# A change to a kernel

A Trainium2 kernel in raw Bass. Each change is traced through the code before it is run; then its result is given, and at the end why.

## The inputs

From the reference program:

~~~python
D_MODEL = 2048
BATCH = 1
SEQ = 256
DEPTH = 1
DEC_BATCH = 8
DEC_SEQ = 4
PAST_LEN = 2048
PAGE_SIZE = 128
N_MEM = 256
D_MIX = D_MODEL
D_A = D_MIX // 4
D_B = D_MIX // 4
D_C = D_MIX // 2
CONV_A_WIDTH = 31
S5_GROUP = 16
S5_GROUPS = D_B // S5_GROUP
S5_STATE = 64
SSD_HEAD_DIM = 64
SSD_HEADS = D_C // SSD_HEAD_DIM
SSD_GROUPS = 2
SSD_HPG = SSD_HEADS // SSD_GROUPS
SSD_STATE = 128
SSD_CONV_WIDTH = 4
SSD_CHUNK = 128
D_XBC = D_C + 2 * SSD_GROUPS * SSD_STATE
D_IN = 2 * D_A + D_B + D_C + D_XBC + SSD_HEADS
IN_SPLITS = (D_A, 2 * D_A, 2 * D_A + D_B, 2 * D_A + D_B + D_C, 2 * D_A + D_B + D_C + D_XBC)
XA_HEADS = 4
XA_HEAD_DIM = D_MODEL // XA_HEADS
D_FF = 5504
FFN_CONV_WIDTH = 3
EPS = 1e-6
kernel_name = "hymba_style_conv_s5_ssd_hybrid_step"
~~~

The reference program's inputs, by name, type and shape:

~~~text
x_prompt: float32 [1, 256, 2048]
x_sample: float32 [8, 4, 2048]
mem_prompt: float32 [1, 256, 2048]
cache_mem_k: float32 [1, 8, 256, 4, 512]
cache_mem_v: float32 [1, 8, 256, 4, 512]
state_conv_a: float32 [1, 8, 30, 512]
state_s5_re: float32 [1, 8, 32, 64]
state_s5_im: float32 [1, 8, 32, 64]
state_conv_c: float32 [1, 8, 3, 1536]
state_ssd: float32 [1, 8, 16, 64, 128]
state_ffn_conv: float32 [1, 8, 2, 5504]
norm_mix_w: float32 [1, 2048]
w_in: float32 [1, 2048, 4112]
conv_a_w: float32 [1, 31, 512]
conv_a_b: float32 [1, 512]
ln_a_w: float32 [1, 512]
ln_a_b: float32 [1, 512]
s5_lam_re: float32 [1, 32, 64]
s5_lam_im: float32 [1, 32, 64]
s5_log_dt: float32 [1, 32]
s5_b_re: float32 [1, 32, 64, 16]
s5_b_im: float32 [1, 32, 64, 16]
s5_c_re: float32 [1, 32, 16, 64]
s5_c_im: float32 [1, 32, 16, 64]
s5_d: float32 [1, 512]
s5_glu_w: float32 [1, 512, 512]
s5_glu_b: float32 [1, 512]
conv_c_w: float32 [1, 4, 1536]
conv_c_b: float32 [1, 1536]
ssd_dt_bias: float32 [1, 16]
ssd_a_log: float32 [1, 16]
ssd_d: float32 [1, 16]
ssd_norm_w: float32 [1, 1024]
w_out: float32 [1, 2048, 2048]
norm_xa_w: float32 [1, 2048]
norm_mem_w: float32 [1, 2048]
xa_wq: float32 [1, 2048, 2048]
xa_wk: float32 [1, 2048, 2048]
xa_wv: float32 [1, 2048, 2048]
xa_wo: float32 [1, 2048, 2048]
norm_ffn_w: float32 [1, 2048]
ffn_w_gate: float32 [1, 2048, 5504]
ffn_w_up: float32 [1, 2048, 5504]
ffn_conv_w: float32 [1, 3, 5504]
ffn_conv_b: float32 [1, 5504]
ffn_w_down: float32 [1, 5504, 2048]
final_norm_w: float32 [2048]
~~~

## The kernel

This version passes the check below. Parts that the changes do not touch are left out, as marked.

~~~python
import math
from contextlib import ExitStack
import concourse.bass as bass
from concourse import mybir
F32 = mybir.dt.float32
F32R = mybir.dt.float32r
ALU = mybir.AluOpType
ACT = mybir.ActivationFunctionType
AX = mybir.AxisListType
P = 128
D = 2048
KT = D // P
NP, NB, NL = 256, 8, 4
NS = NB * NL
T = NP + NS
GW = 512
# ... lines 17 to 30 left out
XH, XD = 4, 512
# ... lines 32 to 42 left out
GROUP_DT = 8 * GW
SERIES = {
# ... lines 45 to 47 left out
    "act_mixers": (("conf_sq", 4), ("conf_s", 1), ("conf_silu", 4), ("cat_a_hi", 4), ("gate_s", 2),
                   ("cat_c_hi", 8), ("qm", 2), ("ps_exp", 1), ("pTm_a", 2), ("osum", 1), ("os_hi", 1)),
    "dve_setup": (("s5_arg", 2), ("theta", 1), ("bc_padded", 4), ("dt_read", 1), ("dt_dve", 3),
                  ("dt_rows", 1), ("u_done", 8), ("conv_a", 4), ("conv_c_taps", 12)),
    "dve_mixers": (("centred", 4), ("conf_read", 1), ("conf_scaled", 4), ("cat_a", 4), ("tok_read", 3),
                   ("gate_read", 2), ("gate_scaled", 8), ("cat_c", 8), ("qm_zero_v", 1), ("ps_max", 1),
                   ("ps_norm", 1), ("pTm_v", 2), ("os_lo", 1)),
    "dve_norms": (("hmix", 16), ("hxa", 16), ("hffn", 16), ("hfin", 8)),
    "pe_mixers": (("glu_mm", 4), ("ex_mm", 5), ("conf_mm", 2), ("mem_t", 8), ("ps_t", 1),
                  ("os_t", 1)),
}
PLACE = {}
for series, kinds in SERIES.items():
    before = 0
    for kind, count in kinds:
# ... lines 63 to 72 left out
    def link(self, ins):
        self.step(ins)
        self.sync()
def hymba_step(nc, I, O):
    ctx = ExitStack()
    sems = {}
    def S(name):
        name = PLACE.get(name, (name, 0))[0]
        if name not in sems:
            sems[name] = ctx.enter_context(nc.semaphore(name))
        return sems[name]
    def at(name, count):
        return S(name), count + PLACE.get(name, (name, 0))[1]
    def alloc(stack, name, shape, dt=F32):
        return stack.enter_context(nc.sbuf_tensor(name, shape, dt))
    with ctx:
# ... lines 89 to 103 left out
        xT = sb("xT", [P, KT, T])
        x_spill = nc.dram_tensor("x_spill", [P, KT, T], F32, kind="Internal").ap()
        ssq = sb("ssq", [P, T])
        sqt = sb("sqt", [P, T])
        rstd = sb("rstd", [P, T])
# ... lines 109 to 117 left out
        def col(base):
            return prm[:, base:base + 1]
        C_MIX, C_XA, C_MEM, C_FFN, C_FIN, C_CAB, C_LNW, C_LNB, C_S5D, C_GLB, C_SNW, C_CCB = \
# ... lines 121 to 134 left out
        hhi = sb("hhi", [P, KT, T], F32R)
        hlo = sb("hlo", [P, KT, T], F32R)
# ... lines 137 to 162 left out
        xc = alloc(mixers, "xc", [P, 12, T])
# ... lines 164 to 181 left out
        va = alloc(lev, "va", [P, 4, T])
# ... lines 183 to 222 left out
        osum = alloc(over, "osum", [P, XD])
# ... lines 224 to 271 left out
        B = [ctx.enter_context(nc.psum_tensor(f"bank{i}", [P, 512], F32)) for i in range(8)]
# ... lines 273 to 285 left out
        G_OUT, G_Q, G_O, G_FF = 0, 4, 8, 12
        FPAIRS = FF // GW
        FTAIL = (FF - FPAIRS * GW) // P
        NG_B = G_FF + 2 * FPAIRS + 2
        NB_DOWN = NG_B * 8
# ... lines 291 to 297 stand in the diff
        KQ = NB * 4
        N_IN_K = 3
        PV_AFTER = {3: (0,), 4: (1, 2), 5: (3,), 6: (4,), 7: (5, 6), 8: (7,)}
# ... lines 301 to 307 left out
        def slab_src(w, s, c0, width):
            return rows_of(w)[s][:, :, bass.ds(c0, width)] if not isinstance(c0, int) \
                else rows_of(w)[s][:, :, c0:c0 + width]
        def slab_dst(slot, width):
            return raw[:, slot, 0:2 * width].rearrange("p (k n) -> p k n", k=2)
        def wait_raw(eng, fill, slot):
            eng.wait_ge(*at(f"raw_loaded{slot}", 16 * (fill + 1)))
# ... lines 315 to 323 left out
        def wait_used_B(eng, g, r):
            if r < 0:
                g, r = g - 1, r + 8
            if isinstance(g, int) and g < 0:
# ... lines 328 to 342 left out
        def _(sp):
            for t in range(2):
                sp.dma_start(xtok[:, t, :], I["x_prompt"][0, t * P:(t + 1) * P, :]).then_inc(S("x_loaded"), 16)
            sp.dma_start(xtok[0:NS, 2, :], I["x_sample"].rearrange("b l d -> (b l) d")).then_inc(S("x_loaded"), 16)
            def first_states():
# ... lines 348 to 350 left out
                def hist_load(dst, src):
                    sp.dma_start(dst, src).then_inc(S("hist_loaded"), 16)
# ... lines 353 to 362 left out
                sp.dma_start(O["s_conv_a"][0][:, 0:HA - NL, :], I["state_conv_a"][0][:, NL:HA, :])\
                   .then_inc(S("st_conv_a_old"), 16)
            for g, cg_ in enumerate(GORDER):
                for s in range(8):
                    sl = 8 * g + s
                    wait_used_A(sp, sl - 4)
                    sp.dma_start(slab_dst(sl % 4, GW), slab_src(w_in, s, cg_ * GW, GW))\
                      .then_inc(S(f"raw_loaded{sl % 4}"), 16)
                    if sl == 3:
                        first_states()
                    if sl == 42:
                        sp.wait_ge(*at("s5_prod", 2 * SJ))
                        sp.dma_start(glu_w[:, :, :], I["s5_glu_w"][0].rearrange("(k p) n -> p k n", p=P))\
                          .then_inc(S("glu_loaded"), 16)
                    if sl in (44, 46):
                        t = (sl - 44) // 2
                        sp.dma_start(mtok[:, t, :], I["mem_prompt"][0, t * P:(t + 1) * P, :])\
                          .then_inc(S("mem_loaded"), 16)
            for g in range(8):
                w = I["xa_wk"][0] if g < 4 else I["xa_wv"][0]
                for s in range(8):
                    sl = NA + 8 * g + s
                    wait_used_A(sp, sl - 4)
                    sp.dma_start(slab_dst(sl % 4, GW), slab_src(w, s, (g % 4) * GW, GW))\
                      .then_inc(S(f"raw_loaded{sl % 4}"), 16)
            def split_group(w, g, c0, width=GW, between=None):
# ... lines 389 to 394 stand in the diff
                        wait_used_B(sp, g, s - 4)
                    else:
                        sp.wait_ge(*at("w_lo", 8 * g + (s - 3)))
                    sp.dma_start(slab_dst(s % 4, width), slab_src(w, s, c0, width))\
                      .then_inc(S(f"raw_loaded{s % 4}"), 16)
            def four_groups(w, g0):
                loop(sp, 4, lambda i: split_group(w, g0 + i, i * GW))
            k_rows = I["cache_mem_k"][0].rearrange("b (t p) h d -> b p t (h d)", p=P)
            v_rows = I["cache_mem_v"][0].rearrange("b (t p) h d -> b p t (h d)", p=P)
            four_groups(I["w_out"][0], G_OUT)
            def load_cache(c, t):
                sp.dma_start(cache(c)[:, t, :], (k_rows if c < NB else v_rows)[c % NB][:, t, :])\
                  .then_inc(S(f"kv_loaded{CACHE_SLOT[c]}"), 16)
            def early_cache(s):
                if s == 0:
                    sp.wait_ge(*at("cat_c", 8))
                    for i in range(2):
                        sp.wait_ge(*at(f"st_ssd{i}", 16 * 4))
# ... lines 413 to 418 left out
            split_group(I["xa_wq"][0], G_Q + 1, GW, between=third_cache)
            with sp.Fori(2, 4) as i:
                split_group(I["xa_wq"][0], G_Q + i, i * GW)
# ... lines 422 to 435 stand in the diff
                split_group(I["ffn_w_up"][0], G_FF + 1 + 2 * i, i * GW)
            loop(sp, FPAIRS, gate_up)
            split_group(I["ffn_w_gate"][0], G_FF + 2 * FPAIRS, FPAIRS * GW, FTAIL * P)
            split_group(I["ffn_w_up"][0], G_FF + 1 + 2 * FPAIRS, FPAIRS * GW, FTAIL * P)
            wd = I["ffn_w_down"][0].rearrange("(f p) n -> f p n", p=P)
            for half in range(2):
                c0 = half * DG * P
                def down(f, j):
                    sp.wait_ge(*at("w_lo", NB_DOWN + half * FT + f - 3))
                    slot = (NB_DOWN + half * FT + j) % 4
                    src = wd[f, :, c0:c0 + DG * P] if isinstance(f, int) \
                        else wd[bass.ds(f, 1), :, c0:c0 + DG * P].rearrange("a p n -> p (a n)")
                    sp.dma_start(raw[:, slot, :], src).then_inc(S(f"raw_loaded{slot}"), 16)
# ... lines 449 to 451 left out
                loop(sp, FT // 4, four)
                for j in range(FT % 4):
                    down(FT - FT % 4 + j, j)
            for n in range(4):
                for t in range(3):
                    w = P if t < 2 else NS
                    if t == 1:
                        sp.wait_ge(*at("y_read_d", n + 1))
                    else:
                        sp.wait_ge(*at("y_read_a", 2 * n + 1 + t // 2))
                    dst = O["y_prompt"][0, t * P:(t + 1) * P, n * 512:(n + 1) * 512] if t < 2 \
                        else O["y_sample"].rearrange("b l d -> (b l) d")[:, n * 512:(n + 1) * 512]
                    sp.dma_start(dst, yst[0:w, 3 * (n % 2) + t, :]).then_inc(S(f"st_y{n % 2}"), 16)
            for name, n in STORES.items():
                sp.wait_ge(*at(name, 16 * n))
        @block.gpsimd
        def _(pool):
# ... lines 469 to 574 left out
            for k in range(DG):
                pool.tensor_scalar(xT[:, k, :], xT[:, k, :], col(C_FIN + k), None, ALU.mult).then_inc(S("xw"), 1)
        @block.tensor
        def _(pe):
# ... lines 579 to 646 left out
            def conf_sum(name, src, bk):
# ... lines 648 to 650 left out
                q.then_inc(S("conf_mm"), 1)
            def export(r):
# ... lines 653 to 678 left out
                q.then_inc(S("ex_mm"), 1)
            def glu(m):
# ... lines 681 to 689 left out
                q.then_inc(S("glu_mm"), 1)
            def hook_in(x):
# ... lines 692 to 745 left out
                if x in (GLU_AT, GLU_AT + 1):
                    glu(2 * (x - GLU_AT))
                    glu(2 * (x - GLU_AT) + 1)
                if 0 <= x - EXPORT_AT < 5:
# ... lines 750 to 756 stand in the diff
            def mem_bank(pair):
                return B[4 + pair if pair < 4 else 6 + pair % 2]
            def turn_mem(pair):
# ... lines 760 to 762 left out
                elif pair == 2:
                    pe.wait_ge(*at("conf_read", 1))
# ... lines 765 to 770 left out
                q.then_inc(S("mem_t"), 1)
# ... lines 772 to 783 left out
            def token_rows(c):
                w = P if c < 2 else NS
                pe.wait_ge(*at("conv_c", 12))
# ... lines 787 to 980 left out
            def ready_cat(k):
                name, n = ("cat_a", k + 1) if k < 4 else ("cat_b", k - 3) if k < 8 else ("cat_c", k - 7)
# ... lines 983 to 986 left out
            four_groups(G_OUT, before_out, "x_out", ready_cat)
# ... lines 988 to 997 left out
            def p_turn(n):
                pe.wait_ge(*at("p_norm", n + 1))
                if n >= 2:
                    pe.wait_ge(*at("pT", n - 1))
                for t in range(MT):
# ... lines 1003 to 1019 stand in the diff
                    pe.wait_ge(*cache_loaded(b))
                for i in range(2):
# ... lines 1022 to 1041 left out
            def sample_values(b):
# ... lines 1043 to 1049 left out
                x.then_inc(S("pv_sample"), 1)
# ... lines 1051 to 1054 left out
            for q in range(KQ + 1):
# ... lines 1056 to 1060 left out
                if r == 2 and n >= 0:
                    if n > 0:
                        scores(n + 1)
                        p_values(n - 1)
                if r == 4 and n >= 0:
                    p_turn(n)
            for n in range(N_IN_K, 8 + 1):
                if n < 7:
                    scores(n + 1)
                if n < 8:
                    p_values(n - 1)
                if n == N_IN_K:
# ... lines 1073 to 1075 left out
                    x.then_inc(S("ps_t"), 1)
                if n < 8:
                    p_turn(n)
                for b in PV_AFTER[n]:
                    if b == 0:
# ... lines 1081 to 1093 stand in the diff
                pe.wait_ge(*at("ff_rows", 16 * 4))
                for i in range(2):
                    q = pe.transpose(B[5][:, i * 86:(i + 1) * 86], frow[:, i, :], ident[0:86, 0:86])
# ... lines 1097 to 1103 left out
            four_groups(G_O, never, "x_o", lambda k: ready_o(k) if k == 0 else None, ff_columns)
# ... lines 1105 to 1172 left out
        def _(sc_):
# ... lines 1174 to 1188 left out
            a(xsum[0:NS, 0, 2:3], xsum[0:NS, 0, 2:3], ACT.Sqrt).then_inc(S("norm_s"), 1)
# ... lines 1190 to 1205 left out
            sc_.dma_start(x_spill, xT[:, :, :]).then_inc(S("x_out_there"), 16)
# ... lines 1207 to 1248 left out
            def first_tap(dst, dst_s, src, src_s, w, b, name):
                a(dst, src, ACT.Identity, scale=w, bias=b).then_inc(S(name), 1)
                a(dst_s, src_s, ACT.Identity, scale=w, bias=b).then_inc(S(name), 1)
# ... lines 1252 to 1265 left out
            a(msum[:, 2:4], msum[:, 2:4], ACT.Sqrt).then_inc(S("mem_s"), 1)
            sc_.wait_ge(*at("mem_v", 2))
            for t in range(MT):
                a(mtok[:, t, :], mtok[:, t, :], ACT.Copy, scale=msum[:, 4 + t:5 + t]).then_inc(S("memn"), 1)
# ... lines 1270 to 1275 left out
            for m in range(4):
                sc_.wait_ge(*at("glu_mm", m + 1))
# ... lines 1278 to 1281 left out
                if m >= 1:
                    sc_.wait_ge(*at("gated_b", m))
                    a(hhi[:, 3 + m, :], hbuf[:, (m - 1) % 2, :], ACT.Copy, scale=0.5).then_inc(S("cat_b_hi"), 1)
            sc_.wait_ge(*at("gated_b", 4))
            a(hhi[:, 7, :], hbuf[:, 1, :], ACT.Copy, scale=0.5).then_inc(S("cat_b_hi"), 1)
# ... lines 1287 to 1289 left out
            a(new_a.rearrange("p (t b l) -> p t b l", t=4, b=NB),
              up[:, :, UP:UP + NB * US].rearrange("p t (b w) -> p t b w", w=US)[:, :, :, HA:US], ACT.Copy)\
                .then_inc(S("compact"), 1)
            for t0, room in ((0, xbr_a), (7, xbr_b)):
                n_t = 7 if t0 == 0 else 5
                a(new_c.rearrange("p (t b l) -> p t b l", t=12, b=NB)[:, t0:t0 + n_t],
                  room[:, :, XP:XP + NB * XS].rearrange("p t (b w) -> p t b w", w=XS)[:, :, :, XS - HC:XS],
                  ACT.Copy).then_inc(S("compact"), 1)
            for r in range(5):
                n_p, n_s = ((HA, NS), (HC, NB * HC), (HC, NB * HC), (HC, NB * HC), (SJ, P))[r]
                wide = 512 if r < 4 else 2 * P
                sc_.wait_ge(*at("ex_mm", r + 1))
                if r == 3:
                    sc_.wait_ge(*at("st_conv_a", 32))
                a(exa(r)[0:n_p, 0, 0:wide], B[4][0:n_p, 0:wide], ACT.Copy).then_inc(S("ex_read"), 1)
                a(exa(r)[0:n_s, 1, 0:wide], B[5][0:n_s, 0:wide], ACT.Copy).then_inc(S("ex_read"), 1)
# ... lines 1306 to 1317 left out
                                      exa(r)[0:SJ, 0, i * P:(i + 1) * P]).then_inc(S("st_s5"), 16)
                        sc_.dma_start(O[f"s_s5_{n_}"][0].rearrange("b (j a) p -> (b j) (a p)", a=2),
                                      exa(r)[:, 1, i * P:(i + 1) * P]).then_inc(S("st_s5"), 16)
# ... lines 1321 to 1326 stand in the diff
                a(mhi[:, k, :], bk[:, (k % 2) * NM:(k % 2 + 1) * NM], ACT.Copy, scale=col(C_MEM + k))\
                    .then_inc(S("m_hi"), 1)
            def k_split(y):
                wait_raw(sc_, (NA + y) // 4, y % 4)
                wait_used_A(sc_, NA + y - 2) if y >= 2 else sc_.wait_ge(*at("conv_c_taps", 12))
                a(khi[:, y % 2, :], raw[:, y % 4, :], ACT.Copy).then_inc(S("kw_hi" if y < NKV else "w_hi"), 1)
# ... lines 1333 to 1341 left out
            def first_s0():
                sc_.wait_ge(*at("cat_a", 4))
                sc_.wait_ge(*at("cat_b", 4))
                sc_.wait_ge(*at("st_s5", 64))
                sc_.wait_ge(*at("st_conv_a", 32))
# ... lines 1347 to 1367 stand in the diff
                if isinstance(g, int) and g == G_OUT and s < 4:
                    sc_.wait_ge(*at("kv_acc", 16))
                else:
                    wait_used_B(sc_, g, s - 2)
                a(whi[:, slot, 0:2 * width], raw[:, s % 4, 0:2 * width], ACT.Copy).then_inc(S("w_hi"), 1)
            def kv_out(g):
# ... lines 1374 to 1377 left out
                for t in range(MT):
                    sc_.wait_ge(*at("kv_acc", 2 * g + t + 1))
                    a(vtok[:, t, (g % 4) * GW:(g % 4 + 1) * GW], B[t][:, :], ACT.Copy).then_inc(S("kv_read"), 1)
                for t in range(MT):
                    sc_.wait_ge(*at("kv_read", 2 * g + t + 1))
                    sc_.dma_start((O["p_mem_k"] if g < 4 else O["p_mem_v"])[0, 0][t * P:(t + 1) * P, g % 4, :],
                                  vtok[:, t, (g % 4) * GW:(g % 4 + 1) * GW]).then_inc(S("st_kv"), 16)
            def k_turned(g):
                for i in range(2):
                    sc_.wait_ge(*at("k_t", 2 * g + i + 1))
                    a(kT[:, 4 * g + 2 * i:4 * g + 2 * i + 2, :], v3(B[6 + i][:, :], NM), ACT.Copy)\
# ... lines 1389 to 1398 left out
            def ssd_states(j):
# ... lines 1400 to 1406 left out
                for i in range(2):
# ... lines 1408 to 1410 left out
                    a(s0T[:, 4 * i:4 * i + 4, :], v3(B[6 + i][:, :], P), ACT.Copy).then_inc(S("s0_T"), 1)
# ... lines 1412 to 1414 left out
            for y in range(NKV):
                k_split(y + 1)
# ... lines 1417 to 1423 stand in the diff
                    sc_.wait_ge(*at("st_out", 1))
                    sc_.dma_start(O["p_ssd"][0, 0].rearrange("(j r) p n -> (r p) j n", r=2), s0T[:, :, :])\
# ... lines 1426 to 1437 left out
                if y == GATE_AT + 1:
                    for g in range(2):
                        sc_.wait_ge(*at("gate_read", g + 1))
# ... lines 1441 to 1447 stand in the diff
            def groups_1_to_3(g0, after_slab):
                with sc_.Fori(1, 3) as i:
                    for s in range(8):
                        split(g0 + i, s)
                for s in range(8):
                    split(g0 + 3, s)
                    after_slab(s)
            def h_hi(w_col, x_name, k):
                sc_.wait_ge(*at(x_name, k + 1))
                a(hhi[:, k, :], xT[:, k, :], ACT.Copy, scale=col(w_col + k)).then_inc(S("h_hi"), 1)
# ... lines 1458 to 1463 left out
            def first_group_after_norm(n, g, w_col, x_name):
                split(g, 0)
                split(g, 1)
                for k in range(12, KT):
                    h_hi(w_col, x_name, k)
                for s in range(2, 8):
                    split(g, s)
                root(n)
            split(G_OUT, 2)
            split(G_OUT, 3)
            wait_used_B(sc_, G_OUT, 1)
            for j in range(YT):
                sc_.wait_ge(*at("gate_scaled", j + 1))
# ... lines 1477 to 1484 stand in the diff
            SCALE = 1.0 / math.sqrt(XD)
            def p_exp(n):
# ... lines 1487 to 1489 left out
                a(pr[:, n % 2, :], B[n % 2][:, 0:NM], ACT.Exp, scale=SCALE, bias=sm[:, n, 1:2],
                  accum_out=sm[:, n, 2:3]).then_inc(S("p_exp"), 1)
            def p_copy(n):
                sc_.wait_ge(*at("p_t", n + 1))
                if n >= 2:
                    sc_.wait_ge(*at("pv", n - 1))
                a(pT[:, n % 2, :, :], v3(B[2][:, (n % 2) * NM:(n % 2 + 1) * NM], P), ACT.Copy).then_inc(S("pT"), 1)
            def o_hi(n):
                h, l = divmod(n, 2)
                sc_.wait_ge(*at("pv", n + 1))
                a(hhi[:, 4 * h:4 * h + 4, l * P:(l + 1) * P], v3(B[4][:, :], P), ACT.Copy).then_inc(S("o_hi"), 1)
# ... lines 1501 to 1504 left out
            a(q_flat[:, :, 0:7 * (NS + NL)].rearrange("p k (b x) -> p k b x", x=NS + NL)[:, :, :, 0:NL],
              q_new[:, :, 0:7, :], ACT.Copy).then_inc(S("qm"), 1)
            a(qm[:, :, 7, NS - NL:NS], q_new[:, :, 7, :], ACT.Copy).then_inc(S("qm"), 1)
            for q in range(KQ + 2):
                if q < KQ:
# ... lines 1510 to 1512 left out
                    a(kc[:, (2 * q) % 4, :, :], v3(B[5 + (2 * q) % 3][:, :], NM), ACT.Copy).then_inc(S("kc_a"), 1)
                n, r = prompt_at(q)
                if n < 0:
                    continue
# ... lines 1517 to 1520 left out
                if r == 4 and n > 0:
                    o_hi(n - 1)
            for n in range(N_IN_K, 8 + 1):
                if n == N_IN_K:
                    sc_.wait_ge(*at("ps_max", 1))
                    a(prs[:, :], B[3][:, 0:NM], ACT.Exp, scale=SCALE, bias=sm[:, 8, 1:2],
# ... lines 1527 to 1530 left out
                if n == N_IN_K:
                    sc_.wait_ge(*at("pTm_zero", 1))
# ... lines 1533 to 1547 stand in the diff
            sc_.dma_start(frow[0:3 * FT - 86, 1, :], cw[86:3 * FT, :]).then_inc(S("ff_rows"), 16)
# ... lines 1549 to 1555 stand in the diff
                return t[:, i, :] if isinstance(i, int) else t[:, bass.ds(i, 1), :].rearrange("p a b -> p (a b)")
            def pcol(r, f):
                return fprm[:, r, f:f + 1] if isinstance(f, int) else fprm[:, r, bass.ds(f, 1)]
            def affine(i, m):
                f = 4 * i + m
                sc_.wait_ge(*at("g_read", f + 1))
                if not (isinstance(i, int) and i == 0):
                    sc_.wait_ge(*at("act", f - 3))
                a(cg[:, m, :], gs[:, m, :], ACT.Identity, scale=pcol(2, f), bias=pcol(3, f)).then_inc(S("aff"), 1)
                a(spad[:, m, :, 2:2 + NL], vsplit(gs[:, m, NP:T], NB), ACT.Copy).then_inc(S("aff"), 1)
            def silu(i, m):
                sc_.wait_ge(*at("taps", 4 * i + m + 1))
                a(cg[:, m, :], cg[:, m, :], ACT.Silu).then_inc(S("silu"), 1)
            def pair(i, mt=GM, width=GW):
                g = G_FF + 2 * i
                if isinstance(i, int) and i == 0:
                    first_group_after_norm(2, g, C_FFN, "x_o")
                    sc_.wait_ge(*at("ff_cols", 3))
                else:
                    for s in range(8):
                        split(g, s, width)
                split(g + 1, 0, width)
                split(g + 1, 1, width)
                for m in range(4):
# ... lines 1580 to 1583 left out
                    split(g + 1, 2 + m, width)
# ... lines 1585 to 1590 left out
            def gate_rows_out():
                for r in range(11):
                    w = P * (min(4 * r + 4, FT) - 4 * r)
                    sc_.wait_ge(*at("fx_t", r + 1))
                    a(fx(r)[:, 0:w], B[r % 8][0:18, 0:w], ACT.Copy).then_inc(S("fx_read"), 1)
# ... lines 1596 to 1601 left out
            for half in range(2):
                base = half * FT
                def down(f, j, turn):
# ... lines 1605 to 1611 left out
                    a(whi[:, slot, :], raw[:, n % 4, :], ACT.Copy).then_inc(S("w_hi"), 1)
                    a(ahi[:, slot, :], one(act, f), ACT.Copy).then_inc(S("a_hi"), 1)
# ... lines 1614 to 1622 left out
            for k in range(DG, KT):
                sc_.wait_ge(*at("x_down", k + 1))
                a(act[:, SQ_AT + k - DG, :], xT[:, k, :], ACT.Square).then_inc(S("fin_sq"), 1)
            sc_.wait_ge(*at("col_t", 1))
            a(xsum[:, 0, 0:2], B[7][:, 0:2], ACT.Sqrt)
            a(xsum[0:NS, 0, 2:3], B[7][0:NS, 2:3], ACT.Sqrt).then_inc(S("norm_s"), 1)
# ... lines 1629 to 1639 left out
        def _(v):
# ... lines 1641 to 1646 left out
            for k in range(KT):
# ... lines 1648 to 1654 left out
                if k == 14:
                    v.wait_ge(*at("norm_s", 1))
                    v.reciprocal(xsum[:, 1, 0:2], xsum[:, 0, 0:2]).then_inc(S("norm_r"), 1)
                    v.reciprocal(xsum[0:NS, 1, 2:3], xsum[0:NS, 0, 2:3]).then_inc(S("norm_r"), 1)
# ... lines 1659 to 1671 left out
            tt, ts, stt = v.tensor_tensor, v.tensor_scalar, v.scalar_tensor_tensor
# ... lines 1673 to 1755 left out
            stt(R_EXP, R_DT, -2.0, R_RAW, ALU.mult, ALU.add).then_inc(S("dt_dve"), 1)
# ... lines 1757 to 1849 left out
            def s5_turn_back(j):
# ... lines 1851 to 1855 left out
                tt(hri[:, j % 2, 0, :], hAB[:, 0, 0, :], hAB[:, 1, 1, :], ALU.subtract).then_inc(S("s5_h"), 1)
# ... lines 1857 to 1906 left out
            for t in range(4):
# ... lines 1908 to 1915 left out
                for w in range(1, WA):
                    wc = col(C_CAW + 4 * w + t)
                    q = stt(va[:, t, 0:NP], up[:, t, w:w + NP], wc, va[:, t, 0:NP], ALU.mult, ALU.add)
                    if w == WA - 1:
                        q.then_inc(S("conv_a"), 1)
                        continue
# ... lines 1922 to 1926 left out
                    if w == 24:
                        me.step(tt(va[:, t, NP:T], va[:, t, NP:T], total, ALU.add))
# ... lines 1929 to 1932 left out
                if t == 1:
# ... lines 1934 to 1936 left out
                    v.reciprocal(msum[:, 4:6], msum[:, 2:4]).then_inc(S("mem_v"), 1)
                if t == 2:
                    s5_gated()
            def conv_c(t):
                v.wait_ge(*at("tap_c", 2 * t + 2))
                for w in range(1, WC):
                    wc = col(C_CCW + 12 * w + t)
                    me.step(stt(xc[:, t, 0:NP], xb(t)[:, w:w + NP], wc, xc[:, t, 0:NP], ALU.mult, ALU.add))
                    vs = vsplit(xc[:, t, NP:T], NB)
                    q = stt(vs, xbr_sample(t)[:, :, w:w + NL], wc, vs, ALU.mult, ALU.add)
                    if w < WC - 1:
# ... lines 1948 to 1961 stand in the diff
                stt(mlo[:, k, :], bk[:, (k % 2) * NM:(k % 2 + 1) * NM], col(C_MEM + k), mhi[:, k, :].bitcast(F32),
                    ALU.mult, ALU.subtract).then_inc(S("m_lo"), 1)
            def k_split(y):
                v.wait_ge(*at("kw_hi", y + 1) if y < NKV else at("w_hi", y - NKV + 1))
                tt(raw_lo[:, y % 4, :], raw[:, y % 4, :], khi[:, y % 2, :].bitcast(F32), ALU.subtract)\
# ... lines 1967 to 1970 left out
            k_split(0)
            for k in range(2, 8):
# ... lines 1973 to 1991 stand in the diff
                v.wait_ge(*at("st_conv_c", 96))
                v.wait_ge(*at("tok_mm", 1))
# ... lines 1994 to 2010 left out
            def chunk_state(c):
# ... lines 2012 to 2016 left out
                else:
# ... lines 2018 to 2020 left out
                    for g in range(2):
                        part = xds[:, g * 512:(g + 1) * 512]
                        tt(part, B[2 + g][:, :], part, ALU.add).then_inc(S("st_read"), 1)
# ... lines 2024 to 2039 left out
            def ssd_a(j):
                for h in range(2):
# ... lines 2042 to 2045 left out
                    for c in range(2):
                        stt(dec[:, h, c * P:(c + 1) * P], B[2 + h][:, c * P:(c + 1) * P],
                            tokT[:, 3 + c, hd:hd + 1], negmask[:, :], ALU.subtract, ALU.add).then_inc(S("seg"), 1)
                    stt(decs[:, h, :], B[2 + h][0:NS, NP:T], tokT[0:NS, 5, hd:hd + 1], negs[:, :],
                        ALU.subtract, ALU.add).then_inc(S("seg"), 1)
            def ssd_b(j):
                v.wait_ge(*at("yo_mm", j + 1))
                tt(yo[:, :], B[4][:, 256:256 + P + NS], eb[:, :], ALU.mult).then_inc(S("yo_read"), 1)
                me.link(stt(hbuf[:, 0, :], xc[:, j, :], col(C_SSDD + j), B[5][:, 0:T], ALU.mult, ALU.add))
# ... lines 2055 to 2057 left out
            def ssd_update(j):
                v.wait_ge(*at("upd_mm", j + 1))
                v.wait_ge(*at("s0_decayed", j + 1))
                for i in range(2):
                    part = s0[:, j % 2, 4 * i:4 * i + 4, :]
                    tt(part, v3(B[6 + i][:, :], NST), part, ALU.add).then_inc(S("upd_read"), 1)
                if j == 3:
                    masked_b(1)
            def gate_root(g):
                v.wait_ge(*at("gate_s", g + 1))
                buf = rstd[:, :] if g == 0 else hbuf[:, 0, :]
                me.link(v.reciprocal(buf, buf))
            def gate_scale(j):
                stt(zs[:, j, :], zs[:, j, :], col(C_SNW + j), rstd[:, :] if j < 4 else hbuf[:, 0, :],
                    ALU.mult, ALU.mult).then_inc(S("gate_scaled"), 1)
            for y in range(NKV):
                k_split(y + 1)
# ... lines 2075 to 2081 stand in the diff
                    token_rows(y - TOKENS_AT - 2)
                if y in (STATES_AT, STATES_AT + 1):
                    chunk_state(y - STATES_AT)
# ... lines 2085 to 2099 left out
                if y == GATE_AT:
                    for g in range(2):
# ... lines 2102 to 2104 left out
                        ts(rstd[:, :] if g == 0 else hbuf[:, 0, :], B[2 + g][:, 0:T], 1.0 / 512, EPS,
# ... lines 2106 to 2114 left out
            def split(g, s, width=GW):
                v.wait_ge(*at("w_hi", 8 * g + (s + 1)))
                wsl = slice(0, 2 * width)
                tt(wlo[:, s % 2, wsl], raw[:, s % 4, wsl], whi[:, s % 2, wsl].bitcast(F32), ALU.subtract)\
                    .then_inc(S("w_lo"), 1)
# ... lines 2120 to 2127 left out
            def q_scale(i, m):
                v.wait_ge(*at("b_acc", 4 * (G_Q + i) + (m + 1)))
                tt(one(qT, 4 * i + m), bank_of(i, m)[:, 0:T], rstd[:, :], ALU.mult).then_inc(S("q_read"), 1)
# ... lines 2131 to 2176 left out
            v.wait_ge(*at("x_back", 16))
# ... lines 2178 to 2196 left out
            def o_lo(n):
                h, l = divmod(n, 2)
                v.wait_ge(*at("o_hi", n + 1))
                tt(hlo[:, 4 * h:4 * h + 4, l * P:(l + 1) * P], v3(B[4][:, :], P),
                   hhi[:, 4 * h:4 * h + 4, l * P:(l + 1) * P].bitcast(F32), ALU.subtract).then_inc(S("o_lo"), 1)
            v.memset(qm[:, 0:KT // 2, :, :], 0.0).then_inc(S("qm_zero_v"), 1)
            for q in range(KQ + 2):
# ... lines 2204 to 2210 left out
                if n < 0:
                    continue
# ... lines 2213 to 2216 left out
                if r == 5 and n > 0:
                    o_lo(n - 1)
            for n in range(N_IN_K, 8 + 1):
# ... lines 2220 to 2228 left out
                    p_norm(n)
                if n == N_IN_K:
                    v.wait_ge(*at("pTm_zero", 1))
# ... lines 2232 to 2245 stand in the diff
                v.tensor_copy(fprm[:, :, :], v3(B[5][:, 0:4 * FT], FT)).then_inc(S("ff_cols"), 1)
                for r in range(2):
                    lo_, hi_ = (0, 32) if r == 0 else (32, FT)
# ... lines 2249 to 2254 left out
            split(G_O, 7)
            add_o = lambda i, m: x_add(G_O, "x_o", i, m)
            groups_1_to_3(G_O, add_o, h_lo_early(2, C_FFN, "hffn"))
            def gate_scale(i, m):
                f = 4 * i + m
                v.wait_ge(*at("b_acc", 4 * G_FF + 8 * i + m + 1))
                tt(gs[:, m, :], B[m][:, 0:T], rstd[:, :], ALU.mult).then_inc(S("g_read"), 1)
            def taps(i, m):
                f = 4 * i + m
                w0, w1 = [fprm[:, r, f:f + 1] if isinstance(f, int) else fprm[:, r, bass.ds(f, 1)] for r in range(2)]
                v.wait_ge(*at("aff", 2 * f + 2))
                hist = fh[:, f, :, :] if isinstance(f, int) \
                    else fh[:, bass.ds(f, 1), :, :].rearrange("p a b r -> p (a b) r")
                v.tensor_copy(spad[:, m, :, 0:2], hist).then_inc(S("tap_step"), 1)
                stt(cg[:, m, 1:NP], gs[:, m, 0:NP - 1], w1, cg[:, m, 1:NP], ALU.mult, ALU.add)\
# ... lines 2270 to 2272 left out
                stt(cs, spad[:, m, :, 1:1 + NL], w1, cs, ALU.mult, ALU.add).then_inc(S("tap_step"), 1)
# ... lines 2274 to 2318 left out
            for half in range(2):
                base = half * FT
                def down(f, j):
                    slot = (NB_DOWN + base + j) % 2
                    v.wait_ge(*at("w_hi", NB_DOWN + base + f + 1))
                    tt(wlo[:, slot, :], raw[:, (NB_DOWN + base + j) % 4, :], whi[:, slot, :].bitcast(F32),
                       ALU.subtract).then_inc(S("w_lo"), 1)
# ... lines 2326 to 2340 left out
            for k in range(DG, KT):
                ts(fT[:, k, :], xT[:, k, :], col(C_FIN + k), None, ALU.mult).then_inc(S("hfin"), 1)
                if k == DG + 3:
                    v.wait_ge(*at("sum_mm", 4))
                    ts(rstd[:, :], B[0][:, 0:T], 1.0 / D, EPS, ALU.mult, ALU.add).then_inc(S("norm_v"), 1)
            v.wait_ge(*at("norm_s", 4))
            v.reciprocal(xsum[:, 1, 0:2], xsum[:, 0, 0:2]).then_inc(S("norm_r"), 1)
            v.reciprocal(xsum[0:NS, 1, 2:3], xsum[0:NS, 0, 2:3]).then_inc(S("norm_r"), 1)
# ... lines 2349 to 2379 left out
~~~

## The check

Each version is built for the chip and then run in the instruction-level simulator with its race detector on. The run must end, and the outputs must be finite and agree with the reference within bounds. A version can fail by a data race, a semaphore race, a deadlock, NaN or inf, wrong values, a read of memory that it has not written, or a refusal by the build. The simulator fills memory that was never written with NaN and refuses most reads of bytes that still belong to an earlier tile.

## Change 1, to the kernel above

~~~diff
--- before.py
+++ after.py
@@ -291,7 +291,7 @@
         DG = 8
         SQ_AT = FT - DG
         S5_AT = 15
-        GLU_AT, EXPORT_AT, CONF_AT = 50, 56, 61
+        GLU_AT, EXPORT_AT, CONF_AT = 50, 56, 58
         TOKENS_AT, STATES_AT, CB_AT, SSD_AT, SSD_HALF, SSD_STEP, GATE_AT = 1, 6, 9, 12, 3, 6, 60
         K_TURN_AT = (10, 17, 29, 35)
         PROMPT_AT, PROMPT_STEP = 16, 6
@@ -389,6 +389,8 @@
                 for s in range(8):
                     if between:
                         between(s)
+                    if isinstance(g, int) and g == G_O and s < 2:
+                        continue
                     if isinstance(g, int) and g == 0 and s < 4:
                         wait_used_A(sp, NS_B + s - 4)
                     elif isinstance(g, int) and g == 0 and s < 6:
@@ -422,14 +424,20 @@
             for t in range(MT):
                 sp.wait_ge(*at("w_lo", 8 * (G_Q + 3) + 6 + 2 * t))
                 load_cache(3, t)
+            def wo_slabs(slabs):
+                for s in slabs:
+                    sp.dma_start(slab_dst(s, GW), slab_src(I["xa_wo"][0], s, 0, GW))\
+                      .then_inc(S(f"raw_loaded{s}"), 16)
             for c in range(4, 2 * NB):
+                if c == 2 * NB - 1:
+                    sp.wait_ge(*at("pv_sample", 4))
+                    wo_slabs((0, 1))
                 if c < 12:
                     sp.wait_ge(*at("kc_t", 8 * (c - 3)))
                 else:
                     sp.wait_ge(*at("pv_sample", c - 11 if c < 15 else 5))
                 for t in range(MT):
                     load_cache(c, t)
-            sp.wait_ge(*at("pv_sample", 4))
             four_groups(I["xa_wo"][0], G_O)
             def gate_up(i):
                 split_group(I["ffn_w_gate"][0], G_FF + 2 * i, i * GW)
@@ -750,7 +758,7 @@
                     export(x - EXPORT_AT)
                 if x == CONF_AT:
                     conf_sum("conv_a", va, 6)
-                if x == CONF_AT + 2:
+                if x == CONF_AT + 3:
                     conf_sum("conf_sq", th, 7)
             for g in range(8):
                 in_group(g, hook_in)
@@ -1003,17 +1011,18 @@
                     c0 = (n % 2) * NM + t * P
                     q = pe.transpose(B[2][:, c0:c0 + P], pr[:, n % 2, t * P:(t + 1) * P], ident[:, :])
                 q.then_inc(S("p_t"), 1)
-            def p_values(n):
+            def p_values(n, part=range(4)):
                 h, l = divmod(n, 2)
                 pe.wait_ge(*at("pT", n + 1))
                 if n >= 1:
                     pe.wait_ge(*at("o_lo", n))
-                for d in range(4):
+                for d in part:
                     for t in range(MT):
                         c0 = (4 * h + d) * P
                         q = mm(B[4][:, d * P:(d + 1) * P], vtok[:, t, c0:c0 + P], pT[:, n % 2, t, :],
                                t == 0, t == MT - 1)
-                q.then_inc(S("pv"), 1)
+                if 3 in part:
+                    q.then_inc(S("pv"), 1)
             def turn_k(q):
                 b, d = divmod(q, 4)
                 if d == 0:
@@ -1081,13 +1090,15 @@
                         pe.wait_ge(*at("pTm_a", 2))
                         pe.wait_ge(*at("pTm_v", 2))
                     sample_values(b)
-            p_values(7)
+            p_values(7, (0, 1))
             pe.wait_ge(*at("osum", 1))
             for d in range(4):
                 x = pe.transpose(B[5][:, d * P:(d + 1) * P], osum[:, d * P:(d + 1) * P], ident[:, :])
             x.then_inc(S("os_t"), 1)
+            p_values(7, (2, 3))
             def ready_o(k):
                 pe.wait_ge(*at("os_lo", 1))
+                pe.wait_ge(*at("o_lo", 8))
             def ff_columns(s):
                 if s != 4:
                     return
@@ -1321,6 +1332,17 @@
             for t in range(4):
                 sc_.wait_ge(*at("centred", t + 1))
                 a(th[:, t, :], va[:, t, :], ACT.Square).then_inc(S("conf_sq"), 1)
+            sc_.wait_ge(*at("conf_read", 1))
+            a(rstd[:, :], rstd[:, :], ACT.Sqrt).then_inc(S("conf_s"), 1)
+            for t in range(12):
+                sc_.wait_ge(*at("conv_c_taps", t + 1))
+                a(xc[:, t, :], xc[:, t, :], ACT.Silu).then_inc(S("conv_c"), 1)
+            for t in range(4):
+                sc_.wait_ge(*at("conf_scaled", t + 1))
+                a(va[:, t, :], va[:, t, :], ACT.Silu, bias=col(C_LNB + t)).then_inc(S("conf_silu"), 1)
+            for t in range(4):
+                sc_.wait_ge(*at("conf_silu", t + 1))
+                a(hhi[:, t, :], va[:, t, :], ACT.Copy).then_inc(S("cat_a_hi"), 1)
             def mem_hi(k):
                 sc_.wait_ge(*at("mem_t", k // 2 + 1))
                 bk = B[4 + k // 2 if k < 8 else 6 + (k // 2) % 2]
@@ -1347,21 +1369,6 @@
                 sc_.wait_ge(*at("st_conv_c", 96))
                 for j in range(2):
                     sc_.dma_start(s0[:, j, :, :], s0_src[j]).then_inc(S(f"s0_loaded{j}"), 16)
-            def conf_end(y):
-                if y == 0:
-                    a(rstd[:, :], rstd[:, :], ACT.Sqrt).then_inc(S("conf_s"), 1)
-                if y == 1:
-                    for t in range(4):
-                        sc_.wait_ge(*at("conf_scaled", t + 1))
-                        a(va[:, t, :], va[:, t, :], ACT.Silu, bias=col(C_LNB + t)).then_inc(S("conf_silu"), 1)
-                    for t in range(4):
-                        sc_.wait_ge(*at("conf_silu", t + 1))
-                        a(hhi[:, t, :], va[:, t, :], ACT.Copy).then_inc(S("cat_a_hi"), 1)
-                if y in (2, 3):
-                    for t in range(6 * (y - 2), 6 * (y - 1)):
-                        a(xc[:, t, :], xc[:, t, :], ACT.Silu).then_inc(S("conv_c"), 1)
-                if y == 3:
-                    first_s0()
             def split(g, s, width=GW):
                 slot = s % 2
                 wait_raw(sc_, NS_B // 4 + 2 * g + s // 4, s % 4)
@@ -1417,7 +1424,8 @@
                 if y < 4:
                     mem_hi(8 + 2 * y)
                     mem_hi(9 + 2 * y)
-                conf_end(y)
+                if y == 3:
+                    first_s0()
                 if y % 8 == 7:
                     kv_out(y // 8)
                 if y == STATES_AT + 3:
@@ -1441,7 +1449,6 @@
                         buf = rstd[:, :] if g == 0 else hbuf[:, 0, :]
                         a(buf, buf, ACT.Sqrt).then_inc(S("gate_s"), 1)
             k_split(NKV + 1)
-            sc_.dma_start(xT[:, :, :], x_spill).then_inc(S("x_back"), 16)
             def root(n):
                 sc_.wait_ge(*at("norm_v", n + 1))
                 a(rstd[:, :], rstd[:, :], ACT.Sqrt).then_inc(S("norm_s"), 1)
@@ -1477,8 +1484,11 @@
                 a(hhi[:, 8 + j, :], zs[:, j, :], ACT.Copy).then_inc(S("cat_c_hi"), 1)
             for i in range(2):
                 sc_.wait_ge(*at(f"st_ssd{i}", 16 * 4))
-            for s in range(4, 8):
-                split(G_OUT, s)
+            split(G_OUT, 4)
+            split(G_OUT, 5)
+            sc_.dma_start(xT[:, :, :], x_spill).then_inc(S("x_back"), 16)
+            split(G_OUT, 6)
+            split(G_OUT, 7)
             groups_1_to_3(G_OUT, h_hi_early(C_XA, "x_out"))
             first_group_after_norm(1, G_Q, C_XA, "x_out")
             groups_1_to_3(G_Q, lambda s: None)
@@ -1533,15 +1543,17 @@
                     sc_.wait_ge(*at("ps_t", 1))
                     for dst, src in turned_p(0):
                         a(dst, src, ACT.Copy).then_inc(S("pTm_a"), 1)
-                if n == 8:
-                    sc_.wait_ge(*at("pv_sample", NB))
-                    a(osum[:, :], B[3][:, :], ACT.Copy).then_inc(S("osum"), 1)
-                o_hi(n - 1)
+                if n < 8:
+                    o_hi(n - 1)
             sc_.wait_ge(*at("s_scores", KQ))
             split(G_O, 0)
+            split(G_O, 1)
+            sc_.wait_ge(*at("pv_sample", NB))
+            a(osum[:, :], B[3][:, :], ACT.Copy).then_inc(S("osum"), 1)
             sc_.wait_ge(*at("os_t", 1))
             a(hhi[:, :, NP:T].rearrange("p (h d) t -> p h d t", d=4),
               B[5][:, :].rearrange("p (d h t) -> p h d t", d=4, h=XH), ACT.Copy).then_inc(S("os_hi"), 1)
+            o_hi(7)
             sc_.wait_ge(*at("os_lo", 1))
             cw = I["ffn_conv_w"][0].rearrange("w (t p) -> (w t) p", p=P)
             sc_.dma_start(frow[:, 0, :], cw[0:86, :]).then_inc(S("ff_rows"), 16)
@@ -1549,7 +1561,7 @@
             sc_.dma_start(frow[3 * FT - 86:86, 1, :], tiles(I["ffn_conv_b"][0])).then_inc(S("ff_rows"), 16)
             sc_.dma_start(fhrow[:, :], I["state_ffn_conv"][0].rearrange("b r c -> (b r) c"))\
                .then_inc(S("ff_rows"), 16)
-            for s in range(1, 8):
+            for s in range(2, 8):
                 split(G_O, s)
             groups_1_to_3(G_O, h_hi_early(C_FFN, "x_o"))
             def one(t, i):
@@ -1948,14 +1960,24 @@
                         me.link(q)
                     else:
                         q.then_inc(S("conv_c_taps"), 1)
-            for t in range(12):
+            for t in range(8):
                 conv_c(t)
             v.wait_ge(*at("conf_mm", 1))
             for t in range(4):
                 stt(va[:, t, :], B[6][:, 0:T], -1.0 / 512, va[:, t, :], ALU.mult, ALU.add).then_inc(S("centred"), 1)
+            for t in range(8, 12):
+                conv_c(t)
             v.wait_ge(*at("centred", 4))
             v.wait_ge(*at("conf_mm", 2))
             ts(rstd[:, :], B[7][:, 0:T], 1.0 / 512, EPS, ALU.mult, ALU.add).then_inc(S("conf_read"), 1)
+            v.wait_ge(*at("conf_s", 1))
+            me.link(v.reciprocal(rstd[:, :], rstd[:, :]))
+            for t in range(4):
+                stt(va[:, t, :], va[:, t, :], col(C_LNW + t), rstd[:, :], ALU.mult, ALU.mult)\
+                    .then_inc(S("conf_scaled"), 1)
+            for t in range(4):
+                v.wait_ge(*at("cat_a_hi", t + 1))
+                tt(hlo[:, t, :], va[:, t, :], hhi[:, t, :].bitcast(F32), ALU.subtract).then_inc(S("cat_a"), 1)
             def mem_lo(k):
                 v.wait_ge(*at("m_hi", k - k % 2 + 2))
                 bk = B[4 + k // 2 if k < 8 else 6 + (k // 2) % 2]
@@ -1973,19 +1995,6 @@
                 mem_lo(k)
             def per_head(q, c, w, h0=0, n=NH):
                 return tokT[0:w, 3 * q + c, h0:h0 + n].unsqueeze(2).to_broadcast([w, n, HP])
-            def conf_end(y):
-                if y == 1:
-                    v.wait_ge(*at("conf_s", 1))
-                    me.link(v.reciprocal(rstd[:, :], rstd[:, :]))
-                    for t in range(4):
-                        stt(va[:, t, :], va[:, t, :], col(C_LNW + t), rstd[:, :], ALU.mult, ALU.mult)\
-                            .then_inc(S("conf_scaled"), 1)
-                if y == 2:
-                    for t in range(4):
-                        v.wait_ge(*at("cat_a_hi", t + 1))
-                        tt(hlo[:, t, :], va[:, t, :], hhi[:, t, :].bitcast(F32), ALU.subtract)\
-                            .then_inc(S("cat_a"), 1)
-                    v.wait_ge(*at("cat_a", 4))
             def token_columns():
                 v.wait_ge(*at("st_s5", 64))
                 v.wait_ge(*at("st_conv_a", 32))
@@ -2075,7 +2084,6 @@
                 if y < 4:
                     mem_lo(8 + 2 * y)
                     mem_lo(9 + 2 * y)
-                conf_end(y)
                 if y == TOKENS_AT + 1:
                     token_columns()
                 if TOKENS_AT + 2 <= y < TOKENS_AT + 5:
@@ -2232,14 +2240,17 @@
                     v.wait_ge(*at("ps_t", 1))
                     for dst, src in turned_p(1):
                         v.tensor_copy(dst, src).then_inc(S("pTm_v"), 1)
-                o_lo(n - 1)
+                if n < 8:
+                    o_lo(n - 1)
             split(G_O, 0)
+            split(G_O, 1)
             v.wait_ge(*at("os_hi", 1))
             tt(hlo[:, :, NP:T].rearrange("p (h d) t -> p h d t", d=4),
                B[5][:, :].rearrange("p (d h t) -> p h d t", d=4, h=XH),
                hhi[:, :, NP:T].bitcast(F32).rearrange("p (h d) t -> p h d t", d=4), ALU.subtract)\
                 .then_inc(S("os_lo"), 1)
-            for s in range(1, 7):
+            o_lo(7)
+            for s in range(2, 7):
                 split(G_O, s)
             def ffn_columns():
                 v.wait_ge(*at("ff_t", 1))
~~~

### Trace

1. The hunks, in order.
- `CONF_AT` goes from 61 to 58. `GLU_AT, EXPORT_AT` stay 50, 56.
- SP `split_group`: slabs 0 and 1 of `G_O` are skipped. `wo_slabs((0, 1))` issues them before cache 15, after `pv_sample` 4 (`raw` slots 0, 1; `raw_loaded0/1`).
- PE hook: the second `conf_sum` is at `CONF_AT + 3` (61 instead of 63), bank 7.
- PE `p_values` gains `part`. `p_values(7)` is cut in two around the `os_t` transposes (banks 4, 5), and `ready_o` adds a wait on `o_lo` 8.
- ACT: `conf_end` is removed. Its Sqrt, Silus and copies go right after `conf_sq` (`rstd`, `xc`, `va`, `hhi[:, 0:4]`). `first_s0` stays at y == 3.
- ACT: the `x_back` DMA moves behind `split(G_OUT, 5)`.
- ACT: `osum` and `o_hi(7)` move behind two `G_O` splits.
- DVE: `centred` moves between `conv_c(7)` and `conv_c(8)`. The rest of `conf_end` goes inline.
- DVE: `o_lo(7)` goes behind `os_lo`, and two `G_O` splits come first.

2. Shared semaphores. `S(name)` takes `PLACE.get(name, (name, 0))[0]`, and `at` adds `PLACE...[1]` to the count. `PLACE` is filled from `SERIES` with a running `before`; the assignment itself is left out, but `S` and `at` show its use. For `pe_mixers`: `("glu_mm", 4), ("ex_mm", 5), ("conf_mm", 2), ("mem_t", 8), ...`. Offsets: `glu_mm` 0, `ex_mm` 4, `conf_mm` 9, `mem_t` 11. These thresholds are right only if PE issues all five exports before the first `conf_mm`.

3. Does PE still issue in that order? The hook runs `export(x - EXPORT_AT)` for x = 56..60, then tests `x == CONF_AT`. Before the change: exports at 56, 57, 58, 59, 60 give values 5, 6, 7, 8, 9; conf at 61 gives 10, at 63 gives 11. After it:
- x = 50, 51: four glus, value 4.
- x = 56, 57: exports 0 and 1, values 5, 6.
- x = 58: export 2 gives 7, then `conf_sum("conv_a", va, 6)` gives 8.
- x = 59: export 3 gives 9.
- x = 60: export 4 gives 10.
- x = 61: `conf_sum("conf_sq", th, 7)` gives 11.
The order is broken: one `conf_mm` increment falls between `ex_mm` 3 and `ex_mm` 4.

4. What do the waits see? ACT runs `sc_.wait_ge(*at("ex_mm", r + 1))`.
- r = 2 waits for 7, met by export 2: right.
- r = 3 waits for 8, met by `conf_sum` at x = 58, before export 3 exists.
- r = 4 waits for 9, met by export 3, before export 4.
DVE's `at("conf_mm", 1)` is 10, met by export 4 at x = 60. That is late but after the conf sum, so harmless. `conf_mm` 2 is 11, met at 61: right.

5. Does something else hold ACT back at r = 3? The printed extra wait is `sc_.wait_ge(*at("st_conv_a", 32))`, a store completion from earlier exported rows, not from PE's export 3. Then ACT reads `B[4][0:n_p, 0:wide]` and `B[5][0:n_s, 0:wide]`, 256 columns. Export 3 writes the exported rows to those banks. Whatever wait on `ex_read` export 3 has in its left-out lines can at most protect the previous reads: the r = 2 reads, `ex_read` up to 6. If it asked for the r = 3 reads, export 3 would be asked to follow the reads of its own result, and in the passing order ACT's r = 3 waits for export 3, so that would have been a deadlock. So ACT's r = 3 read and PE's export 3 write are unordered in both directions. The same holds for r = 4 against export 4. The Trainium skill's PSUM page states that a TensorE write and a ScalarE read of one bank and quadrant at once is a collision, with wrong data for the reader.

6. Could this end as a hang first? ACT's waits 8 and 9 are reached sooner than meant, so ACT's `ex_read` only advances earlier and no PE wait on it starves. At x = 58 PE also waits for `conv_a` before the sum. Whether DVE's conv_a depends on PE work past x = 58 sits in left-out lines. ACT's export reads precede its `conf_sq`, and exports 0 to 4 do not need `conf_sq`. At x = 61 PE waits for `conf_sq` 4, which needs `centred` 4, which needs value 10 and `conv_c(0..7)`. All are reached. No cycle in the printed lines.

7. Could it count as a semaphore race? All increments of this semaphore come from PE matmuls and transposes, which complete in program order by the skill's TensorE page. Value 8 is always the conf sum. The wait is deterministic but aimed at the wrong instruction, so the fault lies in memory.

8. The other series. `act_mixers`: `conf_sq`, `conf_s`, `conf_silu`, `cat_a_hi` keep their order; later `pTm_a`, `osum`, `os_hi` too. `dve_mixers`: `centred`, `conf_read`, `conf_scaled`, `cat_a`, as listed. `conv_c_taps` lies in `dve_setup`, which `centred` does not touch. These close.

9. ACT now writes `hhi[:, 0:4]` sooner. If the last projection group reads them, is it done by then? If slab s covers k = 2s and 2s + 1, tiles 0..3 belong to x = 56, 57. The chain `conf_mm` 2, `conf_read`, `conf_s`, `conf_scaled`, `conf_silu` starts at x = 61, behind them. The matmul lines are left out, so neither what they read nor the slab layout is shown.

10. DVE and ACT handshake: ACT's twelve Silus need `conv_c_taps` 12, which DVE reaches before `conf_mm` 2. DVE's `cat_a` waits on ACT copies which need only `conf_scaled` 4. No cycle.

11. The tail. PE: `p_values(7, (0, 1))`, `osum`, `os_t`, `p_values(7, (2, 3))` with `pv` 8. ACT: `osum`, `os_t`, `os_hi`, then `o_hi(7)` on `pv` 8. DVE: `os_lo` on `os_hi`, then `o_lo(7)` on `o_hi` 8. PE `ready_o` waits for both. Each link points backward. `frow` loads follow `o_hi(7)` and `os_lo`. SP's early slabs keep the `pv_sample` 4 wait that formerly preceded the whole group. `x_back` is still awaited by DVE at 16.

12. Weighing. The certain fault is `CONF_AT` = 58 inside the export range 56..60: the threshold `ex_mm` 4 (value 8) is met by the conf sum, so ACT's read of banks 4 and 5 for r = 3 is unordered with PE's transposes of export 3. It holds on every schedule as a missing order, and arrives before any output is compared. Wrong s5 state rows would be the consequence if it went undetected. A hang from the `conv_a` wait at x = 58 is only possible through unprinted lines. The forecast is a data race on PSUM.

Verdict before the run: it fails with a data race (chance of passing: 4 in 100).

### Result

The version failed with a data race.

~~~text
PsumBankConflict: PSUM bank conflict (core 0): Activation READ(bank4) and the earlier PE WRITE(bank4) both use PSUM bank 4, partitions 0-31, and nothing orders them: the earlier instruction is PE instruction #764 and engine Activation is only synchronized with PE instructions through #753.
Prior Instruction I-2473 :  PE Matmult out=[dt.float32@bank4_set+256:[[512, 3], [1, 128]]] in=[dt.float32@ident_set:[[128, 128], [1, 128]], dt.float32@xbr_b_set+1201:[[1575, 128], [1, 3]]] start_tensor_calc=True stop_tensor_calc=True is_transpose=True tile_size=(128, 32) tile_position=(0, 0) 
Current Instruction I-8860 : ACT Activation wait:S[st_conv_a]>=32 out=[dt.float32@tAB_set:[[1024, 3], [1, 512]]] in=[dt.float32@bank4_set:[[512, 3], [1, 512]], 0, 1, 0] func=ActivationFunctionType.Copy  update:S[act_setup]++1
~~~

## Trying a fix

Step 4 found this fault. ACT instruction I-8860, carrying `st_conv_a` >= 32, is the r = 3 read of `bank4`; I-2473 (PE #764) is export 3's transpose, while ACT is synchronized only through #753. The repair must issue all five exports before the first conf sum.

~~~diff
--- before.py
+++ after.py
@@ -292,5 +292,5 @@
         SQ_AT = FT - DG
         S5_AT = 15
-        GLU_AT, EXPORT_AT, CONF_AT = 50, 56, 58
+        GLU_AT, EXPORT_AT, CONF_AT = 50, 56, 60
         TOKENS_AT, STATES_AT, CB_AT, SSD_AT, SSD_HALF, SSD_STEP, GATE_AT = 1, 6, 9, 12, 3, 6, 60
         K_TURN_AT = (10, 17, 29, 35)
~~~

At x = 60 the hook runs export 4 before the conf sum, so `ex_mm` 1 to 5 give values 5 to 9 and `conf_mm` gives 10 and 11. The second sum falls at x = 63, its place in the passing kernel. Remaining risk lies behind the first fault: DVE's dropped wait on `cat_a` 4, the earlier writes of `hhi[:, 0:4]`, and the new tail order around `G_O`. Those orders close in the printed lines, so a pass is likelier than not. Chance of passing: 77 in 100.

The patched version passed the check.

The run confirms that issuing exports 3 and 4 before the first conf sum cures the fault in the simulator; the patched version was not run on a chip. The try's "must issue all five exports" is too strong: a separate counter for `conf_mm`, with the later offsets adjusted, would also remove this fault. The forecast's "close in the printed lines" leans on left-out matmul lines for `hhi`. Given up: the first sum moves from 58 to 60, the second from 61 to 63.

## Why change 1 failed

The deciding rule is the code's own arithmetic: `SERIES` lists `ex_mm` before `conf_mm` on one counter and `at` adds the counts of the earlier kinds, so an `ex_mm` threshold names its export only while that export is issued before any `conf_mm`. `CONF_AT` 61, beyond the last export at 60, protected this.

A chip would be exposed too: the Trainium skill's PSUM page says a TensorE write and a ScalarE read at once in one bank and quadrant raise `PSUM_COLLISION` and give wrong data. Without overlap in time, ACT can still copy stale rows (not run).

The trace in hindsight. The forecast was right, by the true cause. Steps 3 and 4 decided it: the recounted values and the threshold 8 for r = 3 hold. Step 5 is false in "256 columns": `wide = 512 if r < 4`, so r = 3 reads 512, as the message prints; 256 is r = 4. Step 12's "Wrong s5 state rows" misses the first fault: r = 3 covers `HC` rows of the conv, taken from `xbr_b` in the message; s5 rows are r = 4. Step 5's argument about `ex_read` and step 9's slab layout rested on left-out lines. The message settles that no hidden wait orders the r = 3 read. The patched version settles that the tail and the moved `x_back` pass in the simulator. It does not test the sums at 58 and 61.

To carry over. When several kinds of event share one counter with fixed offsets, and a change moves one producer's place in the loop, list every increment in issue order and check each offset threshold against it.
